# A change to a kernel

A Trainium2 kernel in raw Bass. Each change is traced through the code before it is run; then its result is given, and at the end why.

## The inputs

From the reference program:

~~~python
D_MODEL = 2048
BATCH = 1
SEQ = 256
DEPTH = 1
SSM_WIDTH = D_MODEL // 2
SSM_GROUP = 16
SSM_GROUPS = SSM_WIDTH // SSM_GROUP
SSM_STATE = 64
DT_MIN = 0.001
DT_MAX = 0.1
ATTN_HEADS = 8
HEAD_DIM = 128
ATTN_WIDTH = ATTN_HEADS * HEAD_DIM
MOBA_BLOCK = 256
MOBA_TOPK = 3
Q_BLOCK = 128
REL_BUCKETS = 32
REL_MAX_DIST = 128
D_FF = 4 * D_MODEL
N_MOD = 6
EPS = 1e-6
NEG_INF = -1e30
IN_WIDTH = SSM_WIDTH + 3 * ATTN_WIDTH + 2 * D_MODEL
D_RNN = 2048
N_RNN_BLOCKS = 8
RNN_BLOCK = D_RNN // N_RNN_BLOCKS
CONV_WIDTH = 4
LRU_C = 8.0
N_Q_HEADS = 32
N_KV_HEADS = 4
HEAD_DIM_2 = 64
Q_GROUP = N_Q_HEADS // N_KV_HEADS
WINDOW = 128
ATTN_BLOCK = 128
ROPE_THETA = 10000.0
D_FF_2 = 4 * D_MODEL
RMS_EPS = 1e-6
NEG_INF_2 = -1e30
IN_SPLITS = (D_RNN, D_RNN, N_Q_HEADS * HEAD_DIM_2, N_KV_HEADS * HEAD_DIM_2, N_KV_HEADS * HEAD_DIM_2, D_MODEL, D_MODEL)
IN_OFFSETS = tuple(int(o) for o in np.cumsum(IN_SPLITS)[:-1])
D_IN = int(sum(IN_SPLITS))
_drawn_inputs = setup_inputs
def setup_inputs(seed=0):
    out = dict(first_inputs(seed))
    for name, value in second_inputs(seed + 1).items():
        if name != "x":
            out[name + "_2"] = value
    return out
def setup_inputs(seed=0):
    import zlib
    import numpy as np
    out = dict(_drawn_inputs(seed))
    spreads = {}
    factors = {'rel_bias': 2.681,
     'norm_mix_g': 8.0,
     'ssm_a_re': 64.0,
     'ssm_a_im': 64.0,
     'ssm_log_dt': 64.0,
     'ssm_b_re': 64.0,
     'ssm_b_im': 64.0,
     'ssm_c_re': 64.0,
     'ssm_c_im': 64.0,
     'b_glu': 35.349,
     'norm_mlp_g': 5.078,
     'b_rg_a_2': 61.472,
     'b_rg_x_2': 8.0,
     'attn_sinks_2': 4.004,
     'conv_b_2': 3.519}
    for name, (base, spread) in spreads.items():
        noise = np.random.default_rng([zlib.crc32(name.encode()), seed]).standard_normal(out[name].shape)
        drawn = base * np.exp(spread * noise) if base else spread * noise
        out[name] = __import__('jax').numpy.asarray(drawn.astype(out[name].dtype))
    for name, factor in factors.items():
        out[name] = (out[name] * factor).astype(out[name].dtype)
    return out
~~~

## The kernel

This version passes the check below. Parts that the changes do not touch are left out, as marked.

~~~python
from contextlib import ExitStack
import math
import numpy as np
import concourse.bass as bass
from concourse import mybir
from concourse.alu_op_type import AluOpType as ALU
F32 = mybir.dt.float32
F32R = mybir.dt.float32r
I32 = mybir.dt.int32
ACT = mybir.ActivationFunctionType
AX = mybir.AxisListType.X
P = 128
T = 256
# ... lines 14 to 45 left out
def constants():
    ident = np.eye(P, dtype=np.float32)
    hot = np.zeros((32, 384), np.float32)
    neg = np.zeros((8, 384), np.float32)
    for j in range(384):
        rel = 255 - j
        if rel >= 0:
            hot[bucket_of(rel), j] = 1.0
        else:
# ... lines 55 to 75 stand in the diff
    def one(self):
        self.n += 1
        return self.n
class Points:
    def __init__(self, sem, *names):
        self.sem = sem
        self.value = {name: i + 1 for i, name in enumerate(names)}
# ... lines 83 to 102 left out
        self.banks = 4 if self.two_sums else 2
# ... lines 104 to 124 left out
def program(nc, ctx, I, out, scr_x, scr_b):
    def sb(name, shape, dt=F32):
        return ctx.enter_context(nc.sbuf_tensor(name, shape, dt))
    def sem(name):
        return ctx.enter_context(nc.semaphore(name))
# ... lines 130 to 135 left out
    R = sb("R", [P, 16384], F32R)
    F = sb("F", [P, 24576])
    ident = sb("ident", [P, P])
# ... lines 139 to 142 left out
    part = sb("part", [P, 4])
# ... lines 144 to 147 left out
    PS = ctx.enter_context(nc.psum_tensor("PS", [P, 8, 512], F32))
    def fv(off, n):
        return F[:, off:off + n]
    def f3(off, k, n=T):
        return F[:, off:off + k * n].rearrange("p (k n) -> p k n", k=k)
    w2 = lambda n: I[n].rearrange("o a b -> (o a) b")
# ... lines 154 to 160 stand in the diff
    xn = f3(XN, 2, D)
    csr = f3(BB + 1024, 2, 512)
    bnat, bsr = fv(XN, 2048), F[:, BB:BB + 1024].rearrange("p (q c t) -> p q c t", q=16, c=2)
    X3, u3, xr3, xc3, O3 = f3(XT, 16), f3(U, 8), f3(XR, 16), f3(XC, 16), f3(O, 16)
    q3, k3, bh, vn = f3(Q, 8), f3(K, 8), f3(BH, 8), f3(U, 2, 1024)
    lb = F[:, LB:LB + 2048].rearrange("p (c f s) -> p c f s", c=2, f=8)
    ct = F[:, CT:CT + 2048].rearrange("p (c f s) -> p c f s", c=2, f=8)
    ffr = F[:, FFR:FFR + 2048].rearrange("p (r n) -> p r n", r=2)
# ... lines 169 to 204 left out
    sqt, strip = fv(2048, 1024), lambda q: fv(2048 + (q % 6) * T, T)
    sumt = fv(3072, 256)
    ss2, r1 = fv(8960, 256), fv(8704, 256)
# ... lines 208 to 219 stand in the diff
    h, h_b, yg, ys, ya, mg, h2, hid = (Operand(R, *b) for b in ((0, 1), (1,), (2,), (0,), (3,), (1, 2), (0, 3), (1, 2)))
    HU, H, xc, YA, MG, H2, HID = (Operand(R, *b) for b in ((0, 3), (1, 2), (0, 3), (0, 3), (1, 2), (0, 3), (1, 2)))
    raw_in = [sem(f"raw_in{i}") for i in range(STAGES)]
    hi_done, lo_done, unit_done = sem("hi_done"), sem("lo_done"), sem("unit_done")
    acc_done, row_done = sem("acc_done"), sem("row_done")
    c_in, small_in, x_in, hot_in, bc_in, bias_in, rope_in = (sem(n) for n in (
        "c_in", "small_in", "x_in", "hot_in", "bc_in", "bias_in", "rope_in"))
    x2_in = [sem(f"x2_in{p}") for p in range(4)]
    x_saved, bias_saved, out_saved = sem("x_saved"), sem("bias_saved"), sem("out_saved")
    v_own, a_own, g_own = sem("v_own"), sem("a_own"), sem("g_own")
    vt, at, gt_ = Tally(), Tally(), Tally()
    v_once = Points(sem("v_once"), "ones", "eps", "eps2", "cact", "ldt", "mag_arg", "angle", "turn", "turn2", "f", "f2",
                    "bias", "gfp", "rstd1", "ct2", "ga0", "ga1", "ga2", "A2", "rstd2", "angle2", "rope", "lam", "spc", "ss2", "rstd3", "r1", "y", "rstd4",
                    "rs4", "ms", "msr", "rstdf")
# ... lines 234 to 242 left out
    evac_v = {n: sem("v_" + n) for n in ("u", "ps", "pa", "res1", "ff", "part", "res2", "hid", "conv", "rp", "ap", "o")}
    e_done = sem("e_done")
# ... lines 245 to 251 stand in the diff
    mg_sum, mg_turned, mg_hi, mg_ready = sem("mg_sum"), sem("mg_turned"), sem("mg_hi"), sem("mg_ready")
    n_sq, n_sum, n_scaled, n_hi, h2_ready = (sem(n) for n in ("n_sq", "n_sum", "n_scaled", "n_hi", "h2_ready"))
# ... lines 254 to 259 left out
    ra_a, ra_v, rx_a, rx_v = sem("ra_a"), sem("ra_v"), sem("rx_a"), sem("rx_v")
    yr_a, yr_v, yr_ready = sem("yr_a"), sem("yr_v"), sem("yr_ready")
    q_a, q_turned, q_v = sem("q_a"), sem("q_turned"), sem("q_v")
# ... lines 263 to 268 left out
    panels, unit_src, panel_of = [], [], []
    def panel(name, i, W, k0, nkt, c0, operand, ready, freed, by_token=False):
        v = W.rearrange("(k p) n -> p k n", p=P)
        x = Panel(name, i, len(unit_src), nkt // 2, 2, operand, ready, freed, by_token)
        for u in range(nkt // 2):
            unit_src.append(v[:, k0 + 2 * u:k0 + 2 * u + 2, c0:c0 + 512])
            panel_of.append(x)
        panels.append(x)
        return x
# ... lines 278 to 283 left out
    w_in, w_in2 = w2("w_in"), w2("w_in_2")
# ... lines 285 to 305 left out
    def ffn(W1, W2, src, ready, hidden, c0, name2, freed2):
        for ch in range(4):
            for i in range(4):
                j = c0 + 4 * ch + i
                panel("ff1", j, W1, 0, 16, ch * 2048 + i * 512, src, ready, (evac_v["hid"], j + 1))
            for i in range(4):
                panel(name2, 4 * ch + i, W2, ch * 16, 16, i * 512, hidden,
                      lambda k, j=c0 + 4 * ch: (hid_ready, j + k // 4 + 1), freed2(4 * ch + i), name2 == "o" or ch < 3)
    ffn(w2("w_ff1"), w2("w_ff2"), h2, lambda k: (h2_ready, k + 1), hid, 0, "ff2",
        lambda i: (evac_v["ff"], i + 1) if i < 12 else (evac_v["res2"], i - 11))
    for i in range(4):
# ... lines 317 to 328 stand in the diff
        panel("rp", i, w2("w_rnn_proj_2"), 0, 16, i * 512, xc, lambda k: (yr_ready, k // 4 + 1), (evac_v["rp"], i + 1), True)
    for i in range(4):
        panel("gt", i, w_in2, 0, 16, 8704 + i * 512, H, by_H, (evac_a["gt"], i + 1), True)
    for i in range(4):
        panel("ap", i, w2("w_attn_proj_2"), 0, 16, i * 512, YA, lambda k: (YA_ready, k // 4 + 1), (evac_v["ap"], i + 1), True)
    for i in range(4):
        panel("wo2", i, w2("w_out_2"), 0, 16, i * 512, MG, lambda k: (mg_ready, 4 + k // 4 + 1), (evac_a["wo"], i + 1))
    ffn(w2("w_mlp_up_2"), w2("w_mlp_down_2"), H2, lambda k: (H2_ready, k + 1), HID, 16, "o", lambda i: (evac_v["o"], i + 1))
    assert len(unit_src) == NW
    for i in (0, 16):
        first, second = (x for x in panels if x.name == "ff1" and x.i in (i, i + 1))
# ... lines 340 to 342 left out
        for x in (first, second):
            x.ids = [n for n in range(o, o + 16) if panel_of[n] is x]
# ... lines 345 to 357 stand in the diff
    units = []
    acc_groups = [(1, 0), (1, 1), (2, 0), (2, 1), (3, 0), (3, 1), (4, 0), (4, 1), (5, 0), (5, 1)]
# ... lines 360 to 434 left out
    def sync_program():
        for j, (kind, n, nk, src) in enumerate(units):
# ... lines 437 to 440 left out
            sp.dma_start(words(j).rearrange("p (k n) -> p k n", k=nk), src).then_inc(raw_in[slot(j)], 16)
# ... lines 442 to 451 left out
    def tensor_program():
        free = {b: (h_ready, 8) if b in (2, 3) else None for b in range(8)}
        def wait_bank(b):
            if free[b] is not None:
                pe.wait_ge(*free[b])
        def condition():
            pe.wait_ge(c_in, 32)
            pe.transpose(PS[:, 6, 0:16], S0[0:16, :], ident[0:16, 0:16]).then_inc(p_once.sem, 1)
# ... lines 460 to 485 left out
        def stats(point, src, made, read, bank=4):
# ... lines 487 to 524 left out
        def row_close(q):
# ... lines 526 to 530 left out
            for j in range(8):
                half, c = j % 2, j // 2
# ... lines 533 to 641 left out
        def bias_tiles():
            pe.wait_ge(bias_in, 16 * 9)
            for i in range(4):
                wait_bank(4 + i % 2)
                pe.matmul(PS[:, 4 + i % 2, :], fv(AW + 2320, P), fv(AW + i * 512, 512), start=True, stop=True).then_inc(bh_done, 1)
# ... lines 647 to 663 left out
        def head(hd):
# ... lines 665 to 684 left out
            free[ba] = (ya_ready, hd + 1)
            yield
        def stats3():
            yield
# ... lines 689 to 720 stand in the diff
            for x in range(2):
                pe.matmul(PS[:, ba[x], 0:256], F[hs[x], qt + 128:qt + 256], F[hs[x], KK + kv * T:KK + kv * T + T], start=True, stop=True)
            for x in range(2):
                t = pe.matmul(PS[:, ba[x], 256:384], F[hs[x], qt:qt + 128], F[hs[x], KK + kv * T:KK + kv * T + 128], start=True, stop=True)
# ... lines 725 to 727 left out
            pe.wait_ge(p2_done, pr + 1)
# ... lines 729 to 735 left out
            pe.wait_ge(t2_copied, pr + 1)
            pe.wait_ge(v_copied, 1)
# ... lines 738 to 847 left out
        def side(n):
# ... lines 849 to 872 left out
            if n == end_of["k", 0] + 2:
# ... lines 874 to 876 left out
            if n == end_of["w_out", 3]:
                stats_by_tile("stat2", SQ_RES1 + 3, 0, a_once.at("std2"))
            if n == end_of["ff1", 15] + 3:
# ... lines 880 to 890 stand in the diff
            if n == end_of["ff1", 19] + 2:
                new.append(stats4b())
            if n == end_of["ff1", 19] + 6:
                new.append(turn_x())
# ... lines 895 to 901 stand in the diff
        return [(x.i, *TURNED[x.name])] if x is not None and x.name in TURNED else []
    def turned_bank(i):
        return PS[:, 4 + 2 * (i % 2):6 + 2 * (i % 2), :].rearrange("p a n -> p (a n)")
    TURNED = {"pa": (GB, 0), "ap": (GT, 4)}
    MERGE_TICK = [end_of["rp", 3] + t for t in (1, 2, 3, 5)]
    def vector_program():
# ... lines 908 to 920 left out
        def widened():
            v.wait_ge(small_in, 16 * 18)
            v.tensor_copy(S3[64:96, :].rearrange("p (s n) -> p s n", s=2),
                          ldt[64:96, :].unsqueeze(2).broadcast_to([32, 2, 64])).then_inc(v_once.sem, 1)
        def angles():
# ... lines 926 to 928 left out
            reduce_angle(th_, b_).then_inc(v_once.sem, 1)
# ... lines 930 to 935 left out
        def reduce_angle(x, k):
            v.wait_ge(v_own, vt.one())
            v.tensor_scalar(k, x, 1.0 / TWO_PI, MAGIC, ALU.mult, ALU.add).then_inc(v_own, 1)
            v.wait_ge(v_own, vt.one())
            v.tensor_scalar(k, k, -MAGIC, None, ALU.add).then_inc(v_own, 1)
            v.wait_ge(v_own, vt.one())
            for part_of_two_pi in (C1, C2, C3):
                v.scalar_tensor_tensor(x, k, -part_of_two_pi, x, ALU.mult, ALU.add).then_inc(v_own, 1)
                v.wait_ge(v_own, vt.one())
            return v.tensor_scalar(x, x, 3.1415925, -3.1415925, ALU.min, ALU.max)
# ... lines 946 to 952 left out
        def parameters():
# ... lines 954 to 987 left out
            v.tensor_tensor(d_, d_, g_, ALU.subtract).then_inc(v_own, 1)
# ... lines 989 to 998 left out
            v.tensor_tensor(fr2, mag2, fr2, ALU.subtract).then_inc(v_own, 1)
# ... lines 1000 to 1123 left out
        def modulation(kind, g):
            o = 8 * g if kind == "row" else acc_groups[g][0] * 16 + acc_groups[g][1] * 8
            two = lambda a: a.rearrange("p (h c) -> p h c", h=2)
# ... lines 1127 to 1210 left out
        def glu(p, x):
            full = banks(x)
            t_ = fv(GLT, 512)
# ... lines 1214 to 1225 left out
        def banks(x):
            return PS[:, x.bank:x.bank + 2, :].rearrange("p a n -> p (a n)")
        def both_halves(x):
            i = x.i
            v.wait_ge(*passed(x.name, i))
            if x.name == "u":
# ... lines 1232 to 1234 left out
                v.tensor_tensor(fv(U + 1024 * i, 1024), banks(x), half_sum(i), ALU.add).then_inc(evac_v["u"], 1)
            else:
# ... lines 1237 to 1239 left out
                v.wait_ge(*a_once.at("part%d" % (2 + i)))
                v.tensor_tensor(fv(GA + 1024 * i, 1024), banks(x), half_sum(2 + i), ALU.add).then_inc(v_once.sem, 1)
            yield
        def gate1(x, off, done):
            g = fv(off + 1024 * x.i, 1024)
            v.wait_ge(*passed(x.name, x.i))
            if x.name == "ps":
                v.wait_ge(evac_a["ga"], x.i + 1)
            v.scalar_tensor_tensor(g, g, 1.0, banks(x), ALU.add, ALU.mult).then_inc(done, 1)
            yield
        def gate2(x, off, off1, done, made, op, n0):
            g = fv(off + 1024 * x.i, 1024)
            v.wait_ge(*passed(x.name, x.i))
            v.wait_ge(evac_a["gb" if x.name == "pa" else "gt"], x.i + 1)
            v.wait_ge(made, 4)
            v.scalar_tensor_tensor(g, g, 1.0, banks(x), ALU.add, ALU.mult).then_inc(done, 1)
# ... lines 1256 to 1260 left out
            v.scalar_tensor_tensor(op.lo(4 * x.i, 4), turned_bank(x.i), 0.5, op.hi(4 * x.i, 4).bitcast(F32), ALU.mult, ALU.subtract).then_inc(mg_ready, 1)
        def residual(x, gate, done, n0):
            full, p = banks(x), x.i % 4
            v.wait_ge(*passed(x.name, x.i))
# ... lines 1265 to 1267 left out
            else:
                v.wait_ge(evac_v["part"], p + 1)
# ... lines 1270 to 1280 left out
        def add_squares(p, n0):
            sq = sqt.rearrange("p (k n) -> p n k", k=4)
            v.wait_ge(n_sq, n0 + p + 1)
            if p == 0:
                v.tensor_reduce(ss[:, :], sq, AX, ALU.add).then_inc(n_sum, 1)
            else:
                v.tensor_reduce(sumt, sq, AX, ALU.add).then_inc(v_own, 1)
# ... lines 1288 to 1290 left out
        def added_f(x):
            p = x.i % 4
            full, o = PS[:, x.bank:x.bank + 2, :], Of[:, :, p * 512:p * 512 + 512]
            v.wait_ge(*passed("ff2", x.i))
            if x.i < 4:
                v.tensor_copy(o, full).then_inc(evac_v["ff"], 1)
            else:
                v.wait_ge(evac_v["ff"], x.i - 3)
                v.tensor_tensor(o, o, full, ALU.add).then_inc(evac_v["ff"], 1)
            yield
        def residual_part():
            v.wait_ge(*modacc_at(5, 1))
            v.wait_ge(evac_v["res1"], 4)
            for q in range(4):
# ... lines 1305 to 1309 left out
                t.then_inc(evac_v["part"], 1)
                yield
                yield
        def norm2():
# ... lines 1314 to 1317 left out
            for n in range(10):
# ... lines 1319 to 1323 left out
                if n > 1:
                    for q in (2 * n - 4, 2 * n - 3):
                        v.wait_ge(n_hi, q + 1)
                        v.scalar_tensor_tensor(h2.lo(q), strip(q), mod[:, 48 + q:49 + q], h2.hi(q).bitcast(F32),
                                               ALU.add, ALU.subtract).then_inc(h2_ready, 1)
                if n > 4:
                    yield
        def two_added(x, low, done):
            v.tensor_tensor(g3(low), PS[:, x.bank:x.bank + 4, 0:T], g3(low), ALU.add).then_inc(done, 1)
        def hidden(x, op):
# ... lines 1334 to 1339 left out
            yield
            yield
            v.wait_ge(hid_hi, j + 1)
# ... lines 1343 to 1356 stand in the diff
            v.wait_ge(*v_once.at("angle2"))
            v.tensor_scalar(nz, zz, 0.0, None, ALU.not_equal).then_inc(v_own, 1)
            v.wait_ge(v_own, vt.one())
            v.tensor_scalar(zz, zz, 0.0, None, ALU.is_equal).then_inc(v_once.sem, 1)
        def before_norm3(p):
            yield
            yield
            for m in range(4):
                k = 4 * p + m
                v.wait_ge(hu_hi, k + 1)
                v.scalar_tensor_tensor(HU.lo(k), xr3[:, k, :], gfp[:, k:k + 1], HU.hi(k).bitcast(F32), ALU.mult, ALU.subtract).then_inc(hu_ready, 1)
# ... lines 1368 to 1373 left out
            if p == 0:
                v.tensor_reduce(ss2, sq, AX, ALU.add).then_inc(hu_sum, 1)
            else:
                v.tensor_reduce(sumt, sq, AX, ALU.add).then_inc(v_own, 1)
# ... lines 1378 to 1390 left out
            for n in range(10):
# ... lines 1392 to 1396 left out
                if n > 1:
                    for q in (2 * n - 4, 2 * n - 3):
                        v.wait_ge(n3_hi, q + 1)
                        v.tensor_tensor(H.lo(q), strip(q), H.hi(q).bitcast(F32), ALU.subtract).then_inc(H_ready, 1)
# ... lines 1401 to 1411 left out
        def convolve(x):
            p, full = x.i, banks(x)
            cw = lambda w, k: cols[:, C_CW + 16 * w + k:C_CW + 16 * w + k + 1]
            v.wait_ge(*passed("conv", p))
            if p < 2:
                v.wait_ge(*v_once.at("rstd3"))
                f_ = g3(full)
                v.tensor_tensor(f_, f_, nb(rstd[:, :]), ALU.mult).then_inc(conv_s, 1)
# ... lines 1420 to 1435 left out
            v.tensor_tensor(xc.lo(4 * p, 4), fv(XC + 1024 * p, 1024), xc.hi(4 * p, 4).bitcast(F32), ALU.subtract).then_inc(xc_ready, 1)
        def gate_a(p):
# ... lines 1438 to 1447 left out
            v.wait_ge(*v_once.at("rope"))
            v.scalar_tensor_tensor(gM, gX, 1.0, gM, ALU.add, ALU.mult).then_inc(ra_v, 1)
            v.tensor_tensor(g3(gA), g3(gA), nb(nz), ALU.mult).then_inc(v_own, 1)
# ... lines 1451 to 1454 left out
            v.tensor_tensor(g3(gM), g3(gM), nb(nz), ALU.mult).then_inc(v_own, 1)
            v.wait_ge(v_own, vt.one())
            v.tensor_tensor(g3(gM), g3(gM), nb(zz), ALU.add).then_inc(ra_v, 1)
        def scan(p):
            v.wait_ge(rx_a, p + 1)
            v.scalar_tensor_tensor(gX, gX, 1.0, fv(XC + 1024 * p, 1024), ALU.add, ALU.mult).then_inc(v_own, 1)
# ... lines 1461 to 1468 left out
            t.then_inc(rx_v, 1)
        def gelu2(p):
# ... lines 1471 to 1480 left out
            v.wait_ge(rx_v, p + 1)
            v.scalar_tensor_tensor(g, g, 0.5, fv(XC + 1024 * p, 1024), ALU.mult, ALU.mult).then_inc(yr_v, 1)
            yield
# ... lines 1484 to 1514 stand in the diff
            w = aw2[:, r, :]
            s_ = w[:, 0:768]
            mx, es_, sm = w[:, 1536:1540], w[:, 1540:1544], w[:, 1544:1548]
            yield
            v.wait_ge(s2_done, pr + 1)
            v.wait_ge(rope_in, 64)
            if pr > 1:
                v.wait_ge(o2_done, pr - 1)
# ... lines 1523 to 1535 left out
            two = lambda a: a.rearrange("p (a b) -> p a b", a=2)
            v.tensor_tensor(two(mx), two(mx), skb, ALU.max).then_inc(v_own, 1)
# ... lines 1538 to 1542 left out
            v.wait_ge(x2_done, pr + 1)
# ... lines 1544 to 1552 left out
        def merged(i):
            yield
            v.wait_ge(YA_hi, i + 1)
            v.tensor_tensor(YA.lo(4 * i, 4), fv(Q2 + 1024 * i, 1024), YA.hi(4 * i, 4).bitcast(F32), ALU.subtract).then_inc(YA_ready, 1)
        def added_o(x):
            p, ch = x.i % 4, x.i // 4
            full, o = PS[:, x.bank:x.bank + 2, :], Ot[:, :, p * 512:p * 512 + 512]
            v.wait_ge(*passed("o", x.i))
            if ch == 0:
                v.wait_ge(n4_add, 3)
                v.wait_ge(H2_ready, 16)
                v.tensor_copy(o, full).then_inc(evac_v["o"], 1)
            else:
                v.wait_ge(evac_v["o"], x.i - 3)
                v.tensor_tensor(o, o, full, ALU.add).then_inc(evac_v["o"], 1)
            if x.i == 15:
                v.wait_ge(evac_v["o"], 16)
                v.wait_ge(gpl_in, 16)
                v.tensor_tensor(og3, o, gplb[:, 1536:2048].unsqueeze(1).broadcast_to([P, 2, 512]), ALU.mult).then_inc(o3_scaled, 1)
# ... lines 1572 to 1576 left out
        def norm4():
# ... lines 1578 to 1580 left out
            def scaled(p):
                o = f3(O + 1024 * p, 4)
                v.wait_ge(evac_a["wo"], p + 1)
                v.tensor_tensor(o, o, nb(rstd[:, :]), ALU.mult).then_inc(v_own, 1)
# ... lines 1585 to 1587 left out
            def low_of(k):
                v.wait_ge(n4_hi, k + 1)
                v.scalar_tensor_tensor(H2.lo(k), xr3[:, k, :], gmp[:, k:k + 1], H2.hi(k).bitcast(F32),
                                       ALU.mult, ALU.subtract).then_inc(H2_ready, 1)
# ... lines 1592 to 1663 left out
        def main(n):
            if n == -NADA:
                setup()
            for j in prepared(n):
# ... lines 1668 to 1670 left out
                elif kind == "w":
                    v.wait_ge(hi_done, i + 1)
                    v.tensor_tensor(wlo[:, i % SPN, :], words(j), whi[:, i % SPN, :].bitcast(F32), ALU.subtract).then_inc(lo_done, 1)
# ... lines 1674 to 1719 left out
        def evacuation(x):
# ... lines 1721 to 1737 left out
            if x.name == "rg_a":
                return [gate_a(i)]
            if x.name == "rg_x":
# ... lines 1741 to 1750 stand in the diff
                return [gate2(x, GT, 0, evac_v["ap"], evac_v["rp"], MG, 4)]
            if x.name == "wo2":
                return [sums_wo(x)]
# ... lines 1754 to 1758 left out
    def scalar_program():
        a = act
        def setup():
            a.dma_start(ident[:, :], I["c_ident"]).then_inc(c_in, 16)
            a.dma_start(S0[0:16, :], rows("c")).then_inc(c_in, 16)
            for i in range(2):
                a.dma_start(xn[:, i, :], I["x"][0, i * P:(i + 1) * P, :]).then_inc(x_in, 16)
# ... lines 1766 to 1781 left out
        def x_copies():
            for f2 in range(8):
                a.wait_ge(x_turned, f2 + 1)
                a.copy(fv(XT + f2 * 512, 512), PS[:, 4 + f2 % 3, :]).then_inc(x_copied, 1)
                if f2 % 2:
                    yield
            for i, name in enumerate(("ssm_b_re", "ssm_b_im")):
                a.dma_start(bnat[32 * i:32 * i + 32, :], I[name].rearrange("o (t s) n p -> (o t) (s n p)", s=2)).then_inc(bc_in, 16)
# ... lines 1790 to 1796 left out
        def b_copy():
            a.wait_ge(*p_once.at("b"))
            a.copy(fv(BB, 1024), PS[:, 5:7, :].rearrange("p a n -> p (a n)")).then_inc(a_once.sem, 1)
        def c_loads():
            a.wait_ge(m_turned, 8)
            for i, name in enumerate(("ssm_c_re", "ssm_c_im")):
                a.dma_start(csr[:, i, :].rearrange("q (f n) -> q f n", f=8),
                            I[name].rearrange("o (f g) p n -> (o g p) f n", g=8)).then_inc(bc_in, 16)
# ... lines 1805 to 1829 left out
        def matrices():
# ... lines 1831 to 1833 left out
            for m, ci in ((lb2, 0), (lb2, 1), (lb, 0), (lb, 1)):
                for half in range(2):
                    n += 1
                    a.wait_ge(m_turned, n)
                    a.copy(m[:, ci, 4 * half:4 * half + 4, :], PS[:, 5 + half, :].rearrange("p (a n) -> p a n", a=4)).then_inc(m_copied, 1)
                    yield
                yield
        def matrices_c():
            n = 8
            for ci in range(2):
                for half in range(2):
                    n += 1
                    a.wait_ge(m_turned, n)
                    a.copy(ct[:, ci, 4 * half:4 * half + 4, :], PS[:, 5 + half, :].rearrange("p (a n) -> p a n", a=4)).then_inc(m_copied, 1)
# ... lines 1848 to 1851 left out
            a.copy(fv(SW, 256), PS[:, 6, 0:256]).then_inc(m_copied, 1)
# ... lines 1853 to 1858 left out
        def banks(x):
            return PS[:, x.bank:x.bank + 2, :].rearrange("p a n -> p (a n)")
        def copied(x, dst, done):
            a.wait_ge(*passed(x.name, x.i))
            a.copy(dst, banks(x)).then_inc(done, 1)
# ... lines 1864 to 1903 left out
        def glu(p, x):
            full = banks(x)
# ... lines 1906 to 1942 left out
        def low_sums(x, dst, done):
            a.copy(dst.rearrange("p (k n) -> p k n", k=4), PS[:, x.bank:x.bank + 4, T:2 * T]).then_inc(done, 1)
        def hidden(x, op, name2):
            j = x.i
            r = ffr[:, j % 2, :]
            a.wait_ge(*passed("ff1", j))
# ... lines 1949 to 1954 left out
            if ch:
                a.wait_ge(*passed(name2, 4 * ch - 1))
            a.activation(op.hi(4 * (j % 4), 4), r, ACT.Copy).then_inc(hid_hi, 1)
        def rope_sines():
            a.wait_ge(*v_once.at("angle2"))
            a.activation(cosb, sinb, ACT.Sin, scale=0.5)
            a.activation(sinb, sinb, ACT.Sin).then_inc(a_once.sem, 1)
            warm_sqrt()
        def before_norm3(p):
# ... lines 1964 to 1987 left out
            for n in range(10):
                if 0 < n < 9:
                    for q in (2 * n - 2, 2 * n - 1):
                        a.wait_ge(n3_scaled, q + 1)
                        a.activation(H.hi(q), strip(q), ACT.Copy).then_inc(n3_hi, 1)
                yield
        def convolve(x):
            p, full = x.i, banks(x)
            if p < 2:
                a.wait_ge(conv_s, p + 1)
            else:
                a.wait_ge(*passed("conv", p))
# ... lines 2000 to 2009 left out
            a.wait_ge(*passed("conv", 1))
            a.activation(xc.hi(4 * p, 4), fv(XC + 1024 * p, 1024), ACT.Copy).then_inc(xc_hi, 1)
        def gate_a(x):
            p, full = x.i, banks(x)
            a.wait_ge(*passed("rg_a", p))
            if p:
                a.wait_ge(rx_v, p)
# ... lines 2017 to 2030 left out
        def gate_x(x):
            p, full = x.i, banks(x)
            a.wait_ge(*passed("rg_x", p))
# ... lines 2034 to 2038 left out
        def gelu2(x):
            p, full = x.i, banks(x)
            a.wait_ge(*passed("yr", p))
            if p:
                a.wait_ge(yr_ready, p)
            a.copy(fv(AWK2, 1024), full)
            a.activation(gY, full, ACT.Square).then_inc(yr_a, 1)
            yield
            a.wait_ge(yr_v, 2 * p + 1)
            a.activation(gY, gY, ACT.Tanh, scale=GELU_C).then_inc(yr_a, 1)
            yield
# ... lines 2050 to 2064 stand in the diff
            w = aw2[:, r, :]
            s_, pt = w[:, 0:768], w[:, 768:1536]
            mx, es_, sm = w[:, 1536:1540], w[:, 1540:1544], w[:, 1544:1548]
            yield
            yield
            a.wait_ge(m2_done, pr + 1)
# ... lines 2071 to 2079 left out
            a.wait_ge(t2_done, pr + 1)
# ... lines 2081 to 2085 left out
            a.wait_ge(o2_done, pr + 1)
            a.copy(fv(Q2 + pr * T, 256), PS[:, ba[0], 0:256]).then_inc(o2_copied, 1)
        def merged(i):
            a.wait_ge(o2_copied, 4 * i + 4)
            a.wait_ge(*passed("rp", 3))
            a.activation(YA.hi(4 * i, 4), fv(Q2 + 1024 * i, 1024), ACT.Copy).then_inc(YA_hi, 1)
        def wo_evac(x):
            p, full = x.i, banks(x)
            a.wait_ge(*passed("wo2", p))
# ... lines 2095 to 2126 left out
        def turned_x():
            for j in range(8):
                i, q = j % 2, j // 2
                a.wait_ge(f_turned, j + 1)
                a.copy(Xt[:, i, q * 512:q * 512 + 512], PS[:, 4 + j % 4, :]).then_inc(f_copied, 1)
# ... lines 2132 to 2151 left out
        def side(n):
# ... lines 2153 to 2181 left out
            if n == end_of["k", 0] + 2:
                new.append(bias_tiles())
            new += [head(hd) for hd in range(8) if n == HEAD_TICK[hd]]
            if n in (end_of["w_out", 2], end_of["wo2", 2]):
                warm_sqrt()
            if n == end_of["w_out", 3]:
# ... lines 2188 to 2193 stand in the diff
                    new.append(merged_later(i))
            if n == end_of["wo2", 3]:
                new.append(norm4())
            if n == end_of["ff1", 19] + 6:
                new.append(turned_x())
            if n == end_of["o", 14] - 2:
# ... lines 2200 to 2204 left out
        def once(f, *args):
            f(*args)
            yield
# ... lines 2208 to 2218 left out
        def evacuation(x):
            i = x.i
            if x.name == "part":
                a.wait_ge(*passed("part", i))
                a.copy(half_sum(i), banks(x)).then_inc(a_once.sem, 1)
# ... lines 2224 to 2249 left out
            elif x.name == "ff1":
                return [hidden(x, hid if i < 16 else HID, "ff2" if i < 16 else "o")]
            elif x.name == "ff2" and i > 11:
                return [before_norm3(i - 12)]
            elif x.name == "conv":
                return [convolve(x)]
            elif x.name == "rg_a":
                return [gate_a(x)]
            elif x.name == "rg_x":
# ... lines 2259 to 2268 stand in the diff
                tanh_half(x, fv(1024 * i, 1024), evac_a["gr"])
            elif x.name == "gt":
                if i == 0:
                    a.wait_ge(o2_done, 16)
                tanh_half(x, fv(GT + 1024 * i, 1024), evac_a["gt"])
            elif x.name == "ap":
                return [gate_hi(x, MG, 4)]
            elif x.name == "wo2":
# ... lines 2277 to 2282 left out
    def pool_program():
# ... lines 2284 to 2288 left out
        def small_loads():
# ... lines 2290 to 2302 left out
            for dst, src in small:
                g.dma_start(dst, src).then_inc(small_in, 16)
            for dst, src in ((relb[0:32, :], I["rel_bias"]), (hot[0:32, :], I["c_hot"]), (negr[0:8, :], I["c_neg"]), (part[:, :], I["c_part"])):
                g.dma_start(dst, src).then_inc(hot_in, 16)
        def e_tables():
            for half in range(2):
# ... lines 2309 to 2319 left out
                g.tensor_copy(Es[:, :, 1:2], es2[:, tt:tt + 16].unsqueeze(2)).then_inc(g_own, 1)
                for e in range(7):
# ... lines 2322 to 2325 left out
                    for q in range(0, 16, per):
# ... lines 2327 to 2335 left out
                        g.tensor_tensor(c1, c1, A, ALU.subtract).then_inc(g_own, 1)
# ... lines 2337 to 2350 left out
        def ssm():
# ... lines 2352 to 2354 left out
            for i in range(17):
                m = i - 1
                if m >= 0:
# ... lines 2358 to 2368 left out
                    g.tensor_tensor(s_[:, :, 0, :], s_[:, :, 0, :], ptmp2[:, :, 1, :], ALU.subtract)
                    g.tensor_tensor(s_[:, :, 1, :], s_[:, :, 1, :], ptmp2[:, :, 0, :], ALU.add).then_inc(post_done, 1)
                    scratch["read"] = post_done, m + 1
                for p in range(4):
                    yield from ssm_pause(4 * i + p)
# ... lines 2374 to 2380 stand in the diff
        def second_loads():
            g.wait_ge(x_saved, 16)
            for p, heads, n in ((0, 4, 138), (2, 4, 146), (1, 8, 156), (3, 8, 166)):
                g.wait_ge(ya_ready, heads)
# ... lines 2385 to 2392 stand in the diff
            g.dma_start(gplb, I["norm_mlp_post_2"][0:1, :].broadcast_to([P, D])).then_inc(gpl_in, 16)
        def scaled_o(x):
# ... lines 2395 to 2398 left out
            g.tensor_tensor(Ot[:, :, c], Ot[:, :, c], gplb[:, c].unsqueeze(1).broadcast_to([P, 2, 512]), ALU.mult).then_inc(f_scaled, 1)
# ... lines 2400 to 2441 left out
~~~

## The check

Each version is built for the chip and then run in the instruction-level simulator with its race detector on. The run must end, and the outputs must be finite and agree with the reference within bounds. A version can fail by a data race, a semaphore race, a deadlock, NaN or inf, wrong values, a read of memory that it has not written, or a refusal by the build. The simulator fills memory that was never written with NaN and refuses most reads of bytes that still belong to an earlier tile.

## Change 1, to the kernel above

~~~diff
--- before.py
+++ after.py
@@ -55,21 +55,13 @@
             neg[:, j] = NEG
     inv = np.float32(10000.0) ** (-np.arange(0, 64, 2, dtype=np.float32) / np.float32(64))
     part = np.zeros((P, 4), np.float32)
-    part[:, 0] = np.tile(inv.astype(np.float32), 4)
     par = (np.arange(P) // 16) % 2
     part[:, 1] = (par == 0)
     part[:, 2] = (par == 1)
-    swap = np.zeros((P, P), np.float32)
-    for m in range(P):
-        b, r = m // 64 * 64, m % 64
-        if r < 32:
-            swap[b + r + 32, m] = -1.0
-        else:
-            swap[b + r - 32, m] = 1.0
     q, k = np.arange(P)[:, None], np.arange(P)[None, :]
     mask = np.concatenate([np.where(k > q, 0.0, NEG), np.where(k <= q, 0.0, NEG)], 1).astype(np.float32)
-    swap = np.concatenate([swap, ident[::-1]], 1)
-    return {"c_ident": ident, "c_hot": hot, "c_neg": neg, "c_part": part, "c_swap": swap, "c_mask": mask}
+    return {"c_ident": ident, "c_hot": hot, "c_neg": neg, "c_part": part, "c_flip": ident[::-1], "c_mask": mask,
+            "c_freq": np.tile(inv.astype(np.float32), (P, 1))}
 class Tally:
     def __init__(self):
         self.n = 0
@@ -154,7 +146,7 @@
     rows = lambda n: I[n].rearrange("o (k p) -> (o k) p", p=P)
     XT, GA, GB, U, E0, STG, BB, SW, XN, LB, CT = 0, 0, 4096, 8192, 10240, 12288, 14336, 14336, 17408, 17408, 19456
     Q, K, V, BH, AW, GLT, XR, FFR = 10240, 12288, 14336, 16384, 18432, 20880, 10240, 0
-    XC, Q2, KK, VN, ROT, VT, GW, AWK2, GT, O = 0, 4096, 14336, 15360, 16384, 18432, 17408, 20480, 14336, 4096
+    XC, Q2, KK, VN, ROT, GW, AWK2, GT, O = 0, 4096, 14336, 15360, 16384, 17408, 20480, 14336, 4096
     S0, S1, S2, S3 = (fv(STG + 128 * i, 128) for i in range(4))
     ldt = fv(STG + 512, 2)
     relb, hot, negr = fv(STG + 516, 8), fv(STG + 524, 384), fv(STG + 908, 384)
@@ -208,12 +200,14 @@
     awv = F[:, AW:AW + 3 * 772].rearrange("p (r n) -> p r n", r=3)
     SCALE1 = 128.0 ** -0.5
     aw2 = F[:, 17408:17408 + 2 * 1600].rearrange("p (r n) -> p r n", r=2)
-    cosb, sinb, nz, zz = (fv(ROT + i * 256, 256) for i in range(4))
-    invf = part[:, 0:1]
+    pos, nz, zz = (fv(ROT + i * 256, 256) for i in (1, 2, 3))
+    cosb, sinb, whole = (fv(ROT + i * 64, 64) for i in range(3))
+    pos_col, freq = fv(ROT + 192, 2), fv(8448, 32)
+    RC, RT = 21504, 22528
     Ot, Xt = (F[:, o:o + 4096].rearrange("p (i n) -> p i n", i=2) for o in (O, 14336))
     Of = Ot
     gplb, og3 = fv(18432, 2048), fv(3072, 1024).rearrange("p (i n) -> p i n", i=2)
-    msk, swp, sink = fv(8192, 256), fv(8448, 128), fv(8576, 32)
+    msk, sink = fv(8192, 256), fv(8576, 32)
     gA, gM, gX, gY = fv(GW, 1024), fv(GW + 1024, 1024), fv(GW + 2048, 1024), fv(9216, 1024)
     g3 = lambda v, k=4: v.rearrange("p (k n) -> p k n", k=k)
     nb = lambda v, k=4: v.unsqueeze(1).broadcast_to([P, k, T])
@@ -245,7 +239,7 @@
     bu_done, rot_done, scan_done, z_used, post_done, y_done = (sem(n) for n in (
         "bu_done", "rot_done", "scan_done", "z_used", "post_done", "y_done"))
     gelu_v, gelu_a, yg_ready = sem("gelu_v"), sem("gelu_a"), sem("yg_ready")
-    bh_done, bh_copied, v_turned, v_copied = sem("bh_done"), sem("bh_copied"), sem("v_turned"), sem("v_copied")
+    bh_done, bh_copied, v_copied = sem("bh_done"), sem("bh_copied"), sem("v_copied")
     sc_done, max_done, exp_done, prob_done, pt_done, pt_copied, av_done, ya_hi, ya_ready = (sem(n) for n in (
         "sc_done", "max_done", "exp_done", "prob_done", "pt_done", "pt_copied", "av_done", "ya_hi", "ya_ready"))
     glu_t, glu_v, glu_hi, ys_ready = sem("glu_t"), sem("glu_v"), sem("glu_hi"), sem("ys_ready")
@@ -317,12 +311,12 @@
         panel("conv", i, w_in2, 0, 16, i * 512, H if i > 1 else HU,
               (lambda k: (H_ready, k + 1)) if i > 1 else (lambda k: (hu_ready, k + 1)), (evac_v["conv"], i + 1))
     by_H = lambda k: (H_ready, k + 1)
+    panel("KV", 0, w_in2, 0, 16, 6144, H, by_H, (q_v, 1), True)
     for i in range(4):
         rg_panel("rg_a", i, I["w_rg_a_2"], (ra_a, 3 * i + 1))
-        panel("Q", i, w_in2, 0, 16, 4096 + i * 512, H, by_H, (q_a, i + 1))
+        panel("Q", i, w_in2, 0, 16, 4096 + i * 512, H, by_H, (q_v, 2 * i + 3), True)
         rg_panel("rg_x", i, I["w_rg_x_2"], (rx_a, i + 1))
         panel("yr", i, w_in2, 0, 16, 2048 + i * 512, H, by_H, (yr_a, 3 * i + 1))
-    panel("KV", 0, w_in2, 0, 16, 6144, H, by_H, (q_a, 6))
     for i in range(4):
         panel("gr", i, w_in2, 0, 16, 6656 + i * 512, H, by_H, (evac_a["gr"], i + 1), True)
     for i in range(4):
@@ -345,13 +339,16 @@
     end_of = {(x.name, x.i): x.last for x in panels}
     ends = {x.last: x for x in panels}
     place = {id(x): n for n, x in enumerate(panels)}
+    order = {id(x): n for n, x in enumerate(x for x in panels if x.name not in ("KV", "Q"))}
     for x in panels:
         if x.two_sums:
             x.bank = 4 * (x.i % 2)
         elif x.name in ("o", "conv") or x.name == "ff2" and x.i < 12:
             x.bank = 2 * (x.i % 4)
+        elif x.name in ("KV", "Q"):
+            x.bank = 4
         else:
-            x.bank = 2 * (place[id(x)] % 2)
+            x.bank = 2 * (order[id(x)] % 2)
     def passed(name, i):
         return unit_done, end_of[name, i] + 1
     wada = w2("w_ada")
@@ -689,32 +686,25 @@
             pe.wait_ge(*v_once.at("ss2"))
             stats("stat3", ss2, v_once.at("ss2"), a_once.at("std3"))
             stats("stat3b", ss[:, :], (n_sum, SQ_WO), a_once.at("std3b"), 5)
-        def swap_halves(i, n, dst):
-            pe.wait_ge(rope_in, 64)
-            pe.wait_ge(q_a, i + 1)
-            for m in range(n):
-                bank = 4 + m // 2
-                wait_bank(bank)
-                t = pe.matmul(PS[:, bank, (m % 2) * T:(m % 2) * T + T], swp, dst[:, m * T:m * T + T], start=True, stop=True)
+        def turn_roped(i):
+            pe.wait_ge(q_v, 2 * i + 2)
+            by_half = fv(RC, 1024).rearrange("p (j n) -> p j n", j=2)
+            for m in range(4):
+                bank = 6 + m // 2
+                if m % 2 == 0:
+                    wait_bank(bank)
+                for j in range(2):
+                    o = (m % 2) * T + j * P
+                    t = pe.transpose(PS[:, bank, o:o + P], by_half[:, j, m * P:m * P + P], ident[:, :])
             t.then_inc(q_turned, 1)
-            free[4] = free[5] = (q_v, 3 * i + 1)
-            yield
-        def turn_v2():
-            pe.wait_ge(q_a, 6)
-            wait_bank(6)
-            for m in range(2):
-                for i in range(2):
-                    t = pe.transpose(PS[:, 6, i * T + m * P:i * T + m * P + P], fv(VT + m * T + i * P, P), ident[:, :])
-            t.then_inc(v_turned, 1)
-            free[6] = (v_copied, 1)
-            yield
+            free[6] = free[7] = (q_a, i + 1)
         def pair(pr):
             r, kv = pr % 2, pr // 4
             ba = (4 + 2 * r, 5 + 2 * r)
             w = aw2[:, r, :]
             s_, pt = w[:, 0:768], w[:, 768:1536]
             qt = Q2 + pr * T
-            pe.wait_ge(q_v, 16)
+            pe.wait_ge(q_a, 5)
             hs = [slice(64 * x, 64 * x + 64) for x in range(2)]
             for x in range(2):
                 wait_bank(ba[x])
@@ -880,11 +870,9 @@
                 new.append(turn_f())
             if n == end_of["ff2", 15] + 5:
                 new.append(stats3())
-            for i in range(4):
-                if n == end_of["Q", i] + 1:
-                    new.append(swap_halves(i, 4, fv(Q2 + 1024 * i, 1024)))
-            if n == end_of["KV", 0]:
-                new += [swap_halves(4, 2, fv(VT + 512, 512)), turn_v2()]
+            for i in range(5):
+                if n == ROPED[i] + TURN_LATER:
+                    turn_roped(i)
             new += [pair(pr) for pr in range(16) if n == PAIR_TICK[pr]]
             if n == end_of["wo2", 3]:
                 stats_by_tile("stat4", SQ_WO + 3, 4, a_once.at("std4"))
@@ -895,7 +883,8 @@
             return new
         woven(TICKS, main, side)
     HEAD_TICK = [end_of["v", 0] + 2] * 3 + [end_of["v", 0] + 10] + [end_of["v", 1] + 2] * 3 + [end_of["v", 1] + 11]
-    PAIR_TICK = [end_of["KV", 0] + 1 + 4 * (pr % 2) + 8 * (pr // 2) for pr in range(16)]
+    ROPED, TURN_LATER = [end_of["KV", 0]] + [end_of["Q", i] for i in range(4)], 3
+    PAIR_TICK = [end_of["yr", 3] + 1 + 4 * (pr % 2) + 8 * (pr // 2) for pr in range(16)]
     SOFTPLUS_TICK = end_of["ff1", 4]
     def merges(n):
         x = ends.get(n)
@@ -1343,14 +1332,19 @@
             k = 4 * (j % 4)
             v.tensor_tensor(op.lo(k, 4), r, op.hi(k, 4).bitcast(F32), ALU.subtract).then_inc(hid_ready, 1)
         def rope_tables():
-            pos = sinb.bitcast(I32)
+            two = lambda a: a.rearrange("p (j n) -> p j n", j=2)
             yield
             yield
             v.wait_ge(rope_in, 64)
-            v.tensor_copy(zz, pos).then_inc(v_own, 1)
-            v.wait_ge(v_own, vt.one())
-            v.tensor_scalar(sinb, zz, invf, None, ALU.mult).then_inc(v_own, 1)
-            reduce_angle(sinb, nz).then_inc(v_once.sem, 1)
+            v.tensor_copy(zz, pos.bitcast(I32)).then_inc(v_own, 1)
+            v.wait_ge(v_own, vt.one())
+            v.tensor_tensor(two(nz), two(zz), ident[:, :].unsqueeze(1).broadcast_to([P, 2, P]), ALU.mult).then_inc(v_own, 1)
+            v.wait_ge(v_own, vt.one())
+            v.tensor_reduce(pos_col, two(nz), AX, ALU.add).then_inc(v_own, 1)
+            v.wait_ge(v_own, vt.one())
+            v.tensor_tensor(two(sinb), pos_col.unsqueeze(2).broadcast_to([P, 2, 32]), freq.unsqueeze(1).broadcast_to([P, 2, 32]),
+                            ALU.mult).then_inc(v_own, 1)
+            reduce_angle(sinb, whole).then_inc(v_once.sem, 1)
             yield
             v.wait_ge(*a_once.at("sin2"))
             one_less_two_squares(cosb)
@@ -1484,31 +1478,29 @@
             yield
             v.wait_ge(yr_a, 3 * p + 3)
             v.tensor_tensor(xc.lo(4 * p, 4), g, xc.hi(4 * p, 4).bitcast(F32), ALU.subtract).then_inc(yr_ready, 1)
-        def rope(i, dst, n, t_):
-            if i < 4:
-                yield
-                yield
-            d3, t3 = g3(dst, n), g3(t_, n)
-            sw3 = PS[:, 4:6, :].rearrange("p a n -> p (a n)")[:, 0:n * T].rearrange("p (k n) -> p k n", k=n)
-            v.wait_ge(q_turned, i + 1)
+        def rope(x):
+            i = 0 if x.name == "KV" else x.i + 1
+            g = 16 if i else 8
+            c, t_ = (fv(RC, 1024), fv(RT, 1024)) if i else (fv(RT, 512), fv(RT + 512, 512))
+            by_freq = lambda a: a.rearrange("p (j g f) -> p j g f", j=2, f=32)
+            full = PS[:, x.bank:x.bank + 2, 0:32 * g].rearrange("p j (g f) -> p j g f", f=32)
+            table = lambda a: a.rearrange("p (j f) -> p j f", j=2).unsqueeze(2).broadcast_to([P, 2, g, 32])
+            v.wait_ge(*passed(x.name, x.i))
             v.wait_ge(*v_once.at("rope"))
-            if i:
-                v.wait_ge(q_v, 3 * i)
-            v.tensor_tensor(t3, sw3, nb(sinb, n), ALU.mult).then_inc(q_v, 1)
-            v.tensor_tensor(d3, d3, nb(cosb, n), ALU.mult).then_inc(q_v, 1)
-            if i < 4:
-                yield
-            v.wait_ge(q_v, 3 * i + 2)
-            v.tensor_tensor(d3, d3, t3, ALU.add).then_inc(q_v, 1)
-            if i < 4:
-                return
-            v.wait_ge(q_v, 15)
-            for j in range(4):
-                src = dst[64 * (j % 2):64 * (j % 2) + 64, (j // 2) * T:(j // 2) * T + T]
-                for half in range(2):
-                    t = v.tensor_copy(F[64 * half:64 * half + 64, KK + j * T:KK + j * T + T], src)
+            v.wait_ge(*((q_turned, i) if i else (v_copied, 1)))
+            v.tensor_tensor(by_freq(c), full, table(cosb), ALU.mult)
+            v.tensor_tensor(by_freq(t_), full, table(sinb), ALU.mult).then_inc(q_v, 1)
+            yield
+            v.wait_ge(q_v, 2 * i + 1)
+            halves = lambda a: a.rearrange("p (h s f) -> p h s f", s=2, f=32)
+            for s in range(2):
+                a, b = halves(c)[:, :, s, :], halves(t_)[:, :, 1 - s, :]
+                o = a
+                if i == 0:
+                    o = fv(RC, 1024).rearrange("p (h d s f) -> p h d s f", d=2, s=2, f=32)[:, :, :, s, :]
+                    a, b = (y.unsqueeze(2).broadcast_to([P, 8, 2, 32]) for y in (a, b))
+                t = v.tensor_tensor(o, a, b, (ALU.subtract, ALU.add)[s])
             t.then_inc(q_v, 1)
-            yield
         def pair(pr):
             r, kv = pr % 2, pr // 4
             ba = (4 + 2 * r, 5 + 2 * r)
@@ -1741,10 +1733,8 @@
                 return [scan(i)]
             if x.name == "yr":
                 return [gelu2(i)]
-            if x.name == "Q":
-                return [rope(i, fv(Q2 + 1024 * i, 1024), 4, fv(KK, 1024))]
-            if x.name == "KV":
-                return [rope(4, fv(VT + 512, 512), 2, fv(15872, 512))]
+            if x.name in ("Q", "KV"):
+                return [rope(x)]
             if x.name == "rp":
                 return [gate1(x, 0, evac_v["rp"])]
             if x.name == "ap":
@@ -2050,15 +2040,12 @@
             yield
             a.wait_ge(yr_v, 2 * p + 2)
             a.activation(xc.hi(4 * p, 4), gY, ACT.Copy).then_inc(yr_a, 1)
-        def keys_values(x):
-            full = banks(x)
+        def values2(x):
             a.wait_ge(*passed("KV", 0))
-            a.wait_ge(rx_v, 4)
-            a.copy(fv(VT + 512, 512), full[:, 0:512]).then_inc(q_a, 1)
-            a.copy(fv(VT, 512), full[:, 512:1024]).then_inc(q_a, 1)
-            yield
-            a.wait_ge(v_turned, 1)
-            a.copy(fv(VN, 512), PS[:, 6, :]).then_inc(v_copied, 1)
+            a.copy(fv(VN, 512).rearrange("p (j n) -> p j n", j=2), PS[:, x.bank:x.bank + 2, 256:512]).then_inc(v_copied, 1)
+        def roped(i):
+            a.wait_ge(q_turned, i + 1)
+            a.copy(fv(Q2 + 1024 * (i - 1) if i else KK, 1024), PS[:, 6:8, :].rearrange("p a n -> p (a n)")).then_inc(q_a, 1)
         def pair(pr):
             r = pr % 2
             ba = (4 + 2 * r, 5 + 2 * r)
@@ -2188,6 +2175,9 @@
                 new.append(norm2())
             if n == end_of["w_out", 3] + 8:
                 rope_sines()
+            for i in range(5):
+                if n == ROPED[i] + TURN_LATER:
+                    new.append(once(roped, i))
             new += [pair(pr) for pr in range(16) if n == PAIR_TICK[pr]]
             for i in range(4):
                 if n == MERGE_TICK[i]:
@@ -2259,10 +2249,8 @@
                 gate_x(x)
             elif x.name == "yr":
                 return [gelu2(x)]
-            elif x.name == "Q":
-                copied(x, fv(Q2 + 1024 * i, 1024), q_a)
             elif x.name == "KV":
-                return [keys_values(x)]
+                values2(x)
             elif x.name == "gr":
                 if i == 0:
                     a.wait_ge(yr_ready, 4)
@@ -2374,7 +2362,7 @@
         def bias_loads():
             g.wait_ge(y_done, 16)
             g.wait_ge(bias_saved, 16)
-            g.dma_start(fv(AW + 2320, P), I["c_swap"][:, P:2 * P]).then_inc(bias_in, 16)
+            g.dma_start(fv(AW + 2320, P), I["c_flip"]).then_inc(bias_in, 16)
             for hd in range(8):
                 src = bass.AP(tensor=scr_b.tensor, offset=scr_b.offset + hd * 384, ap=[[1, P], [1, T]])
                 g.dma_start(fv(AW + hd * T, T), src).then_inc(bias_in, 16)
@@ -2385,8 +2373,8 @@
                 g.wait_ge(unit_done, n)
                 g.dma_start(fv(XR + 1024 * p, 1024), scr_x[:, 1024 * p:1024 * p + 1024]).then_inc(x2_in[p], 16)
         def rope_loads():
-            for dst, src in ((sinb.bitcast(I32), I["positions_2"][0:1, :].broadcast_to([P, T])), (msk, I["c_mask"]),
-                             (swp, I["c_swap"][:, 0:P]), (sink, I["attn_sinks_2"][0:1, :].broadcast_to([P, 32]))):
+            for dst, src in ((pos.bitcast(I32), I["positions_2"][0:1, :].broadcast_to([P, T])), (msk, I["c_mask"]),
+                             (freq, I["c_freq"]), (sink, I["attn_sinks_2"][0:1, :].broadcast_to([P, 32]))):
                 g.dma_start(dst, src).then_inc(rope_in, 16)
         def last_weight():
             g.wait_ge(evac_a["wo"], 4)
~~~

### Trace

1. Hunks in order.
- `constants()`: drops the swap matrix; adds `c_flip` [128,128] and `c_freq` [128,32].
- Names: `VT` goes. `pos`, `nz`, `zz` sit at 16640, 16896, 17152. `cosb`, `sinb`, `whole` are 64 columns each from 16384; `pos_col` is at 16576, `freq` at 8448, `RC` at 21504, `RT` at 22528.
- `v_turned` goes.
- Panels: `KV` moves before `rg_a` 0. `Q` and `KV` become by-token, freed by `q_v`.
- Banks: `KV`/`Q` take 4,5; the panels of the `else` branch alternate by `order`.
- PE: `turn_roped` into banks 6,7; `pair` waits `q_a` 5.
- `PAIR_TICK` now starts from `yr` 3.
- DVE: `rope_tables` and `rope` rewritten.
- ACT: `values2` and `roped` replace `keys_values` and the Q copies.
- Pool: loads `c_flip`, `pos`, `freq`.

2. Rope tables. `zz` gets the positions along the free axis. Multiplying by `ident` as [P,2,128] and reducing leaves position j*128+p in `pos_col[p,j]`. Multiplying by `freq` gives `sinb[p, j, f]`, 64 columns. The reference frequencies were `np.tile(inv, 4)` down partitions; they now run along columns, same 32 values. `v_own` tally: copy, product, reduce and angle product each increment once. Three explicit `vt.one()` waits follow, and the fourth opens `reduce_angle`. Balanced.

3. Does overwriting `nz` lose anything? Its diagonal products are read by the reduce, which completes before `pos_col` is used. The later `not_equal` reads `zz`, still the positions. `nz` and `zz` stay 256 wide for `nb(nz)`. `cosb`, `sinb`, `whole` and `pos_col` end at 16578, below `pos` at 16640. The angle write lies inside the old `cosb`/`sinb` span, after `v.wait_ge(rope_in, 64)`, and four DMAs still give 64. `ident` is read intact. Closed.

4. Shape of the product for Q. By-token output has token half j in bank 4+j and 512 features per bank: `g` = 16 groups of 32. `table` is [P,2,16,32] with a zero step over g; `full` and `c` match. One PSUM input and one SBUF input, which the Trainium skill's PSUM page allows on VectorE. Each operand has three free dimensions. Second stage: s=0 gives c0 − t1, s=1 gives c1 + t0. The old matrix had −x[r+32] for r<32 and +x[r−32] otherwise, so the sign is equal. `o = a` is element-aligned in-place; s=0 touches c0, s=1 touches c1, and neither writes `t_`.

5. Shape for KV. `g` = 8, columns 0:256 are K. `c` = 22528..23039, `t_` = 23040..23551, inside 24576. Output `RC` splits as h=8, d=2, s=2, f=32: 1024 columns. Each K head is stored twice, side by side, so block m of 128 columns is head m duplicated. Transposed, it fills both partition halves of `KK + m*T`, which is what the removed tensor copies built. Columns 256:512 are V: `w_in_2` offsets give K at 6144 and V at 6400. `VN` receives (j, 256 features) with token on the partition, the old layout of `i*T + m*P`.

6. Semaphore counts. Rope index i (KV 0, Q x.i+1) increments `q_v` to 2i+1 after the products and 2i+2 after the combination. Freed values: KV 1, Q0 3, Q3 9; all equal 2i+1. `turn_roped(i)` waits 2, 4, … 10. `q_turned` rises to i+1 and ACT `roped(i)` waits for it. `q_a` ends at 5, which `pair` waits for. Does the unsignalled first product leave a gap? DVE is strict FIFO and ends its products in order; the second carries the increment. The combination of c and t waits on `q_v` 2i+1, so the same-engine read-after-write has a semaphore. Its last instruction signals for both halves.

7. Reuse of `RC` and `RT`. Q0 writes both after `q_turned` 1, reached after `turn_roped(0)` has waited `q_v` 2, so the KV combination and the PE read are over. Q3 waits `q_turned` 4 likewise. Closed.

8. Banks 4,5: KV is read by ACT (V) and DVE (K). Can these meet in one bank? DVE waits `(v_copied, 1)` before its products, so no. Because of that wait, `q_v` 1 also covers ACT's read when Q0 overwrites. KV follows conv 3; conv 2 held bank 4 and has its own freed value. Banks 6,7: `wait_bank(6)` and `wait_bank(7)` precede the writes, then both are freed by `(q_a, i+1)`. In `turn_roped`, m=0 goes to 6[0:256], m=1 to 6[256:512], m=2 and 3 to bank 7; each 128-column transpose is separate and nothing accumulates. ACT copies 1024 columns to `Q2 + 1024*(i-1)`, so pair pr finds `Q2 + pr*T`.

9. Does `order` put neighbours in one bank? Skipping KV and Q, rg_a 0, rg_x 0, yr 0 alternate between 0 and 2. Q between them uses 4,5. Q0 to Q3 share 4,5 with three panels between them. The main loop's bank wait is left out, though it already serves conv in all eight banks.

10. Pair timing. KV moved from after `yr` 3 to before, so the new end of `yr` 3 is the old end of KV; the ticks are unchanged but gelu2(3) is now closer. `aw2` spans 17408..20607 and overlaps gA, gM, gX and the first 128 columns of `AWK2`. Can pair 1 overwrite 20544.. while gelu2(3) reads? That read is on DVE, gelu2 follows it with `v.wait_ge(v_own, vt.one())`, and pair 1 starts at tick +5, after gelu2's four yields. ACT's part of `pair` waits `m2_done`, incremented by DVE later in its FIFO. Scan(3) is earlier still. Closed.

11. Deadlock. `turn_roped(i)` is issued three ticks after the panel; DVE's combination sits one yield after it. ACT's `roped` shares the PE's tick and waits only for it. DVE's rope for KV needs `v_copied`, issued in ACT's evacuation itself. Q0's wait for `q_turned` 1 comes after rg_a 0 and eight Q units, beyond tick +3. No cycle appears.

12. Earlier writes to `VN` (15360) and `KK` (14336) by ACT, and use of 21504..23551. Visible owners: first-layer V, BB and Xt outside this phase, XR ends at 14336, GW starts at 17408, AWK2 ends at 21504. `GT` is first written after `o2_done` 16. The body of `convolve` is partly left out, so scratch there cannot be excluded; nothing printed collides. The old `rx_v` 4 wait protected `VT` over gM, and `VT` no longer exists.

13. `c_flip` carries the old right half; `bias_in` still counts nine DMAs. How constants reach DRAM is left out, including treatment of the reversed view.

14. Forecast: nothing found breaks order, count or value. The riskiest new access is ACT and DVE both reading banks 4,5 for KV, closed by `v.wait_ge(*((q_turned, i) if i else (v_copied, 1)))`. The residual risk is unseen scratch in the columns of step 12. A pass is expected.

Verdict before the run: it passes the check (chance of passing: 77 in 100).

### Result

The version passed the check. It also gave the right result on a Trainium2 chip.

## Why change 1 passed

A near version failed with a data race:

~~~text
PsumBankConflict: PSUM bank conflict (core 0): DVE READ(PS) and the earlier Activation READ(PS) both use PSUM bank 4, partitions 0-31, and nothing orders them: the earlier instruction is Activation instruction #802 and engine DVE is only synchronized with Activation instructions through #801.
Prior Instruction I-29521 : ACT TensorCopy wait:S[unit_done]>=496 out=[dt.float32@F_set+15360:[[24576, 128], [1, 512]]] in=[dt.float32@PS_set+2304:[[4096, 128], [512, 2], [1, 256]]]  update:S[v_copied]++1
[cut]
~~~

From that version to this one:

~~~diff
--- before.py
+++ after.py
@@ -1488,9 +1488,6 @@
             v.wait_ge(*passed(x.name, x.i))
             v.wait_ge(*v_once.at("rope"))
-            if i:
-                v.wait_ge(q_turned, i)
+            v.wait_ge(*((q_turned, i) if i else (v_copied, 1)))
             v.tensor_tensor(by_freq(c), full, table(cosb), ALU.mult)
-            if i == 0:
-                v.wait_ge(v_copied, 1)
             v.tensor_tensor(by_freq(t_), full, table(sinb), ALU.mult).then_inc(q_v, 1)
             yield
~~~

The easiest place to break was the KV panel. It takes banks 4 and 5, and two engines now read them: ACT in `values2` (columns 256:512, V) and DVE in `rope` (columns 0:256, K). Both start from `passed("KV", 0)`, which orders neither against the other.

`v.wait_ge(*((q_turned, i) if i else (v_copied, 1)))` keeps it right. For KV, `i` is 0, so DVE waits for ACT's copy before either product reads PSUM.

The near version had `v.wait_ge(v_copied, 1)` only between the two products. The product with `table(cosb)` therefore read the banks unordered with ACT. The message names ACT's read at `PS_set+2304`, which is column 256 of bank 4 (4*512+256), written to `F_set+15360`, the `VN` buffer, and incrementing `v_copied`. DVE was synchronised only through #801, while the copy is #802. The message as printed gives DVE no id, but the cosine product is the only DVE read of those banks that the moved wait newly covers.

Disjoint columns and two reads do not help. The rule, in the message and in the Trainium skill's PSUM page, is that two engines may not touch one bank × 32-partition quadrant at once, reads against reads included. The near version on a chip: not run.

In the kernel before the change, ACT alone evacuated KV through `full[:, 0:512]` and `full[:, 512:1024]`, so no second engine read those banks.

The trace in hindsight. The forecast was right. Step 8 decided it: it asked whether ACT and DVE can meet in one bank and closed with the `v_copied` wait, the line missing ahead of the near version's first product. The recount agrees: `q_v` reaches 2i+1 and 2i+2, `q_a` ends at 5, and `RT`'s KV halves end at 23551.

Some closures rested on left-out lines: the main bank wait (step 8), the bodies of `gelu2` and `pair` (step 10), scratch in `convolve` (step 12), and the transport of `c_flip` to DRAM (step 13). The simulator pass settles these for the checker. The correct chip result shows that run's values were right, but does not by itself prove every ordering.

To carry over. When a change splits the evacuation of one PSUM panel between ScalarE and VectorE, check that one engine waits for the other's completion before its first read of the shared bank, even when both only read and their columns are disjoint.
